# Top-k threshold search: new split of the counting between the two engines, a new scratch target for the scalar engine's count, and score masking for later heads moved inside the search rounds

A Trainium2 kernel in raw Bass, reviewed for correctness before it was run.

## The reference

~~~python
import math
import jax, jax.numpy as jnp
from jax import lax
import numpy as np
D_MODEL = 1024
BATCH = 1
SEQ = 2048
DEPTH = 1
PLE_DIM = 256
HEAD_DIM = 64
ATTN_HEADS = 8
KV_HEADS = 2
ATTN_WIDTH = ATTN_HEADS * HEAD_DIM
IDX_HEADS = 4
IDX_DIM = 64
TOPK_MAX = 256
Q_BLOCK = 128
POOL_WINDOWS = (2, 4, 8, 16)
POOL_GROUPS = len(POOL_WINDOWS)
POOL_WIDTH = D_MODEL - ATTN_WIDTH
POOL_GROUP_DIM = POOL_WIDTH // POOL_GROUPS
MIX_WIDTH = ATTN_WIDTH + POOL_WIDTH
D_FF = 4 * D_MODEL
ROPE_THETA = 500000.0
ROT_DIM = HEAD_DIM // 4
EPS = 1e-6
ATTN_SCALE = HEAD_DIM ** -0.5
IDX_SCALE = IDX_DIM ** -0.5
IN_WIDTHS = (ATTN_HEADS * HEAD_DIM,
             KV_HEADS * HEAD_DIM,
             KV_HEADS * HEAD_DIM,
             IDX_HEADS * IDX_DIM,
             IDX_DIM,
             IDX_HEADS,
             POOL_WIDTH)
IN_WIDTH = sum(IN_WIDTHS)
IN_SPLITS = tuple(int(v) for v in np.cumsum(IN_WIDTHS)[:-1])
kernel_name = "hybrid_dsa_pool_parallel_block"
def rmsnorm(x, g):
    xf = x.astype(jnp.float32)
    y = xf * lax.rsqrt(jnp.mean(xf * xf, axis=-1, keepdims=True) + EPS)
    return (y * g.astype(jnp.float32)).astype(x.dtype)
def rope_tables(positions):
    inv_freq = ROPE_THETA ** (-jnp.arange(0, ROT_DIM, 2, dtype=jnp.float32) / ROT_DIM)
    ang = positions.astype(jnp.float32)[..., None] * inv_freq
    return jnp.cos(ang)[:, :, None, :], jnp.sin(ang)[:, :, None, :]
def rope_partial(x, cos, sin):
    half = ROT_DIM // 2
    x1, x2, rest = x[..., :half], x[..., half:ROT_DIM], x[..., ROT_DIM:]
    c, s = cos.astype(x.dtype), sin.astype(x.dtype)
    return jnp.concatenate([x1 * c - x2 * s, x2 * c + x1 * s, rest], axis=-1)
def dsa_attention(q, k, v, q_idx, k_idx, w_idx):
    B, S, H, Dh = q.shape
    G = k.shape[2]
    R = H // G
    n_keep = min(TOPK_MAX, S // 4)
    nb = S // Q_BLOCK
    key_pos = jnp.arange(S)
    q_pos = key_pos.reshape(nb, Q_BLOCK)
    gather = jax.vmap(lambda table, idx: table[idx])
    def to_blocks(a):
        return a.reshape((B, nb, Q_BLOCK) + a.shape[2:]).swapaxes(0, 1)
    def block(args):
        qb, qib, wb, tq = args
        logits = jnp.einsum('bqhd,bsd->bqhs', qib, k_idx).astype(jnp.float32) * IDX_SCALE
        score = jnp.einsum('bqh,bqhs->bqs', wb.astype(jnp.float32), jax.nn.relu(logits))
        causal = key_pos[None, :] <= tq[:, None]
        score = jnp.where(causal[None], score, -jnp.inf)
        _, sel = lax.top_k(score, n_keep)
        valid = sel <= tq[None, :, None]
        kg = gather(k, sel)
        vg = gather(v, sel)
        qg = qb.reshape(B, Q_BLOCK, G, R, Dh)
        s = jnp.einsum('bqgrd,bqkgd->bqgrk', qg, kg).astype(jnp.float32) * ATTN_SCALE
        s = jnp.where(valid[:, :, None, None, :], s, -jnp.inf)
        pr = jax.nn.softmax(s, axis=-1).astype(vg.dtype)
        o = jnp.einsum('bqgrk,bqkgd->bqgrd', pr, vg)
        return o.reshape(B, Q_BLOCK, H * Dh)
    out = lax.map(block, (to_blocks(q), to_blocks(q_idx), to_blocks(w_idx), q_pos))
    return out.swapaxes(0, 1).reshape(B, S, H * Dh)
def pool_mixer(u, w_grp, scale):
    B, S, C = u.shape
    ug = u.reshape(B, S, POOL_GROUPS, POOL_GROUP_DIM)
    csum = jnp.cumsum(ug.astype(jnp.float32), axis=1)
    t = jnp.arange(S)
    means = []
    for g, w in enumerate(POOL_WINDOWS):
        cg = csum[:, :, g]
        lag = jnp.pad(cg, ((0, 0), (w, 0), (0, 0)))[:, :S]
        cnt = jnp.minimum(t + 1, w).astype(jnp.float32)[None, :, None]
        means.append((cg - lag) / cnt)
    mean = jnp.stack(means, axis=2)
    r = (mean - ug.astype(jnp.float32)).astype(u.dtype)
    y = jnp.einsum('bsgc,gcd->bsgd', r, w_grp)
    return y.reshape(B, S, C) * scale
def setup_inputs(seed: int = 0) -> dict:
    key = jax.random.key(seed)
    ks = jax.random.split(key, 20)
    f32 = jnp.float32
    def nrm(k, shape, fan_in):
        return jax.random.normal(k, shape, f32) * (fan_in ** -0.5)
    def gain(k, n):
        return 1.0 + 0.05 * jax.random.normal(k, (DEPTH, n), f32)
    x = jax.random.normal(ks[0], (BATCH, SEQ, D_MODEL), f32)
    p = jax.random.normal(ks[1], (DEPTH, BATCH, SEQ, PLE_DIM), f32)
    offset = jax.random.randint(ks[2], (BATCH, 1), 0, 4096, dtype=jnp.int32)
    positions = (offset + jnp.arange(SEQ, dtype=jnp.int32)[None, :]).astype(jnp.int32)
    return {
        "x": x,
        "p": p,
        "positions": positions,
        "g_mix_pre": gain(ks[3], D_MODEL),
        "w_in": nrm(ks[4], (DEPTH, D_MODEL, IN_WIDTH), D_MODEL),
        "w_pool": nrm(ks[5], (DEPTH, POOL_GROUPS, POOL_GROUP_DIM, POOL_GROUP_DIM), POOL_GROUP_DIM),
        "pool_scale": 1.0 + 0.1 * jax.random.normal(ks[6], (DEPTH, POOL_WIDTH), f32),
        "w_o": nrm(ks[7], (DEPTH, MIX_WIDTH, D_MODEL), MIX_WIDTH),
        "g_mix_post": gain(ks[8], D_MODEL),
        "g_mlp_pre": gain(ks[9], D_MODEL),
        "w_up": nrm(ks[10], (DEPTH, D_MODEL, D_FF), D_MODEL),
        "w_down": nrm(ks[11], (DEPTH, D_FF, D_MODEL), D_FF),
        "g_mlp_post": gain(ks[12], D_MODEL),
        "w_ple_gate": nrm(ks[13], (DEPTH, D_MODEL, D_MODEL), D_MODEL),
        "w_ple_proj": nrm(ks[14], (DEPTH, PLE_DIM, D_MODEL), PLE_DIM),
        "g_ple_post": gain(ks[15], D_MODEL),
    }
def reference(x, p, positions, g_mix_pre, w_in, w_pool, pool_scale, w_o, g_mix_post,
              g_mlp_pre, w_up, w_down, g_mlp_post, w_ple_gate, w_ple_proj, g_ple_post):
    B, S, _ = x.shape
    cos, sin = rope_tables(positions)
    h = x
    for i in range(DEPTH):
        hn = rmsnorm(h, g_mix_pre[i])
        z = hn @ w_in[i]
        zq, zk, zv, zqi, zki, zw, zp = jnp.split(z, IN_SPLITS, axis=-1)
        q = rope_partial(zq.reshape(B, S, ATTN_HEADS, HEAD_DIM), cos, sin)
        k = rope_partial(zk.reshape(B, S, KV_HEADS, HEAD_DIM), cos, sin)
        v = zv.reshape(B, S, KV_HEADS, HEAD_DIM)
        qi = rope_partial(zqi.reshape(B, S, IDX_HEADS, IDX_DIM), cos, sin)
        ki = rope_partial(zki.reshape(B, S, 1, IDX_DIM), cos, sin)[:, :, 0]
        wi = zw * (IDX_HEADS ** -0.5)
        attn_out = dsa_attention(q, k, v, qi, ki, wi)
        pool_out = pool_mixer(zp, w_pool[i], pool_scale[i])
        mix = jnp.concatenate([attn_out, pool_out], axis=-1) @ w_o[i]
        h = h + rmsnorm(mix, g_mix_post[i])
        hn = rmsnorm(h, g_mlp_pre[i])
        m = jnp.square(jax.nn.relu(hn @ w_up[i])) @ w_down[i]
        h = h + rmsnorm(m, g_mlp_post[i])
        gate = jax.nn.sigmoid(h @ w_ple_gate[i])
        e = p[i] @ w_ple_proj[i]
        h = h + rmsnorm(gate * e, g_ple_post[i])
    return h
_drawn_inputs = setup_inputs
def setup_inputs(seed=0):
    import zlib
    import numpy as np
    out = dict(_drawn_inputs(seed))
    spreads = {}
    factors = {}
    for name, (base, spread) in spreads.items():
        noise = np.random.default_rng([zlib.crc32(name.encode()), seed]).standard_normal(out[name].shape)
        drawn = base * np.exp(spread * noise) if base else spread * noise
        out[name] = __import__('jax').numpy.asarray(drawn.astype(out[name].dtype))
    for name, factor in factors.items():
        out[name] = (out[name] * factor).astype(out[name].dtype)
    return out
~~~

## The kernel before

This version passed the check below.

Parts that the change does not touch are left out, as marked.

~~~python
from contextlib import ExitStack
import numpy as np
import concourse.bass as bass
from concourse import mybir
P = 128
F32 = mybir.dt.float32
F32R = mybir.dt.float32r
I32 = mybir.dt.int32
ALU = mybir.AluOpType
ACT = mybir.ActivationFunctionType
AX_X = mybir.AxisListType.X
HEAD = 64
Q_HEADS = 8
KV_HEADS = 2
IDX_HEADS = 4
KEEP = 256
WINDOWS = (2, 4, 8, 16)
HALO = 16
ROT_HALF = 8
THETA = 500000.0
EPS = 1e-6
MASKED = -1.0e30
LEAST = -3.0e38
ROUND = 12582912.0
TWO_PI = (6.28125, 1.9340515136718750e-3, 2 * np.pi - 6.28125 - 1.9340515136718750e-3)
PI_SAFE = 3.1415925
TILES = 16
STEPS = [(0, 1, P, 2 * P)] + [(i, 2, P * (i + 2), P * (i + 3)) for i in range(1, TILES - 1, 2)] + [(TILES - 1, 1, TILES * P, 0)]
def blocks_of(keys):
    tiles = keys // P
    n = -(-tiles // 4)
    cuts = [tiles * b // n * P for b in range(n + 1)]
    return [(lo, hi - lo) for lo, hi in zip(cuts, cuts[1:])]
ROUNDS = 32
PICK = 1 + 4 * ROUNDS + 8
ROUND_CUTS = (0, 5, 6, 10, 14, 18, 22, 27, 32, 32, 32)
def counted_by_act(keys):
    return keys // P // 2 * P
class Count:
    def __init__(self, per_group):
        self.per = per_group
        self.before = [sum(per_group[g] * STEPS[g][1] for g in range(n)) for n in range(len(STEPS))]
    def at(self, g, t, k):
        return self.before[g] + t * self.per[g] + k
def hybrid_block(nc, x, p, positions, g_mix_pre, w_in, w_pool, pool_scale, w_o, g_mix_post,
                 g_mlp_pre, w_up, w_down, g_mlp_post, w_ple_gate, w_ple_proj, g_ple_post, out):
    S, D = x.shape[1], x.shape[2]
    T = S // P
    K = D // P
    W_IN = w_in.shape[2]
    FF = w_up.shape[2]
    PLE = p.shape[3]
    KP = PLE // P
    G = len(WINDOWS)
    Z_A, Z_B = 512, 1024
    Z_POOL = W_IN - G * P
    Z_C = Z_POOL - Z_B
    CH = 512
    CT = CH // P
    NCH = S // CH
    FT = FF // P
    QUARTERS = 4
    QF = FT // QUARTERS
    PIECES = 2 * FT
    AHEAD = 3
    ZB = Q_HEADS + IDX_HEADS + 2 * (KV_HEADS + 1)
    NQ = Q_HEADS + IDX_HEADS
    assert (S, D, T, K, FT) == (2048, 1024, 16, 8, 32) and Z_C == HEAD + IDX_HEADS
    h2_dram = nc.dram_tensor("h2_scratch", [S, D], F32, kind="Internal").ap()
    hnT_dram = nc.dram_tensor("hnT_scratch", [P, K, S], F32, kind="Internal").ap()
    q_dram = nc.dram_tensor("q_scratch", [S, NQ * HEAD], F32, kind="Internal").ap()
    pool_dram = nc.dram_tensor("pool_scratch", [P, G, S], F32, kind="Internal").ap()
    with ExitStack() as ctx:
        def alloc(stack):
            return lambda name, shape, dt=F32: stack.enter_context(nc.sbuf_tensor(name, shape, dt))
        def sem(name):
            return ctx.enter_context(nc.semaphore(name))
        bank = ctx.enter_context(nc.psum_tensor("bank", [P, 8, 512], F32))
# ... lines 79 to 118 left out
        wo_sb = sbB("wo_sb", [P, K, D])
        score = sbB("score", [P, S])
        work = sbB("work", [P, S])
        probs = sbB("probs", [P, 3, S])
        relu = sbB("relu", [P, 2, 512])
        probsT = sbB("probsT", [P, 2, 512])
        mask = sbB("mask", [P, S])
        kept = sbB("kept", [P, S])
        q_t = sbB("q_t", [P, NQ, 2, HEAD])
        q_parts = sbB("q_parts", [P, NQ, P], F32R)
# ... lines 129 to 282 left out
        UP = ((0, 1), (4, 5))
        DOWN = (((4, 5, 6, 7), (0, 1, 2, 3)), ((0, 1, 2, 3), (4, 5, 6, 7)))
        HN = 4
        KS = K // HN
        def split4(ap):
            return ap.rearrange("p (a b) -> p a b", b=P)
        def rounds_of(part):
            return range(ROUND_CUTS[part], ROUND_CUTS[part + 1])
        def piece_width(p):
# ... lines 292 to 304 left out
        def _(sp):
# ... lines 306 to 363 left out
            def step_traffic(i, g, first, first_tail=False):
# ... lines 365 to 367 left out
                for e in range(2):
                    heads = q_dram[bass.ts(i, P), 0:Q_HEADS * HEAD].rearrange("p (a d) -> p a d", d=HEAD)
                    sp.dma_start(q_t[:, 0:Q_HEADS, e, :], heads).then_inc(q_ld, 16)
                if top_blocks[g]:
                    for e in range(2):
                        heads = q_dram[bass.ds(P * i + P, P), Q_HEADS * HEAD:].rearrange("p (a d) -> p a d", d=HEAD)
                        sp.dma_start(q_t[:, Q_HEADS:, e, :], heads).then_inc(qi_ld, 16)
                if not first:
                    tail_traffic(i - 1, first_tail)
# ... lines 377 to 430 left out
        def _(pool):
# ... lines 432 to 452 left out
            MIXER_STEPS = 10
            def mixer(i, first):
# ... lines 455 to 457 left out
                W = HALO + P
# ... lines 459 to 501 left out
            for g, (i0, n, _, _) in enumerate(STEPS):
# ... lines 503 to 507 left out
                if g < 2 or n == 1:
                    for t in range(n):
                        attn_step(t)
                else:
                    with pool.Fori(0, n) as t:
                        attn_step(t)
# ... lines 514 to 520 left out
        def _(act):
            act.wait_ge(turns_rdy, 1)
            nc.scalar.activation(trig[:], turns[:], ACT.Sin).then_inc(trig_rdy, 1)
            def evacuate_z(i, u, stored):
                zb = zs[:, u, :, :]
                if stored is not None:
                    act.wait_ge(q_st[u], stored)
                act.wait_ge(za_ps, i + 1)
                nc.scalar.activation(zb[:, 0:8, :], bank[:, 2, :].rearrange("p (a d) -> p a d", d=HEAD),
                                     ACT.Copy, scale=HEAD ** -0.5).then_inc(za_ev, 1)
                act.wait_ge(zb_ps, i + 1)
                nc.scalar.copy(zb[:, 12:16, :].rearrange("p (a e) d -> p a e d", e=2), twice(bank[:, 3, 0:128])).then_inc(zb_ev, 1)
# ... lines 533 to 536 left out
                nc.scalar.activation(w_idx[:, i, :], bank[:, 4, HEAD:Z_C], ACT.Copy,
                                     scale=HEAD ** -0.5 * IDX_HEADS ** -0.5).then_inc(zc_ev, 1)
            def evacuate_pool(i, first):
                act.wait_ge(zp_ps, i + 1)
                if not first:
                    act.wait_ge(mixer_step, 10 * i)
                nc.scalar.copy(zp[:, :, HALO:], split4(bank[:, 5, :])).then_inc(zp_ev, 1)
# ... lines 544 to 547 left out
            def step(i, u, x_round, stored, first=False, last=False):
                if not first:
                    evacuate_k(i - 1)
                if not last:
                    act.wait_ge(xT_ps, i + 1)
                    act.wait_ge(x_ld[1 - u], x_round)
                    nc.scalar.activation(xn[:], x_in[:, 1 - u, :], ACT.Square, scale=float(D) ** -0.5,
                                         accum_out=ss[:, 1 - u:2 - u]).then_inc(ss_rdy, 1)
                evacuate_z(i, u, stored)
                evacuate_pool(i, first)
            act.wait_ge(x_ld[0], 16)
            nc.scalar.activation(xn[:], x_in[:, 0, :], ACT.Square, scale=float(D) ** -0.5,
                                 accum_out=ss[:, 0:1]).then_inc(ss_rdy, 1)
            step(0, 0, 16, None, first=True)
            step(1, 1, 32, None)
            with act.Fori(0, (T - 4) // 2) as ii:
                step(2 * ii + 2, 0, 16 * ii + 32, 16 * ii + 16)
                step(2 * ii + 3, 1, 16 * ii + 48, 16 * ii + 16)
            step(T - 2, 0, 8 * T, 8 * T - 16)
            step(T - 1, 1, None, 8 * T - 16, last=True)
            evacuate_k(T - 1)
            def split_queries(i, indexer):
                if indexer:
                    act.wait_ge(qiT_ps, i)
                    nc.scalar.copy(q_parts[:, Q_HEADS:, :], split4(bank[:, 2, :])).then_inc(qi_hi, 1)
                act.wait_ge(qT_ps, i + 1)
                for n in range(2):
                    nc.scalar.copy(q_parts[:, 4 * n:4 * n + 4, :], split4(bank[:, 5 + n, :])).then_inc(q_hi, 1)
            def idx_relu(g, t):
                n = 0
                for o, w in blocks_of(STEPS[g][3]):
                    for h in range(IDX_HEADS):
                        act.wait_ge(idx_ps, idx_n.at(g, t, n + 1))
                        if n >= 2:
                            act.wait_ge(score_step, score_n.at(g, t, n - 1))
                        nc.scalar.activation(relu[:, n % 2, 0:w], bank[:, n % 2, 0:w], ACT.Relu).then_inc(relu_rdy, 1)
                        n += 1
            def count_below(g, t, rounds):
                if not top_blocks[g]:
                    return
                n = counted_by_act(STEPS[g][3])
                for k in rounds:
                    act.wait_ge(pick_step, pick_n.at(g, t, 1 + 4 * k))
                    if k > 0:
                        act.wait_ge(below_rdy, round_n.at(g, t, k))
                    nc.scalar.activation(relu[:].rearrange("p a b -> p (a b)")[:, 0:n], score[:, 0:n], ACT.Sign, scale=-1.0,
                                         bias=threshold[:].bitcast(F32), accum_out=below[:]).then_inc(below_rdy, 1)
            def evacuate_oT(i):
                act.wait_ge(oT_ps, i + 1)
                nc.scalar.copy(mixT_t[:, 0:4, :], split4(bank[:, 5, :])).then_inc(mixT_rdy, 1)
            def tail_sums(i):
                for n in range(2):
                    act.wait_ge(wo_ps, i + 1)
                    nc.scalar.activation(hn2_t[:, n * 512:(n + 1) * 512], bank[:, n, :], ACT.Square,
                                         scale=float(D) ** -0.5, accum_out=ssB[:, n:n + 1]).then_inc(ssB_rdy, 1)
            def tail_norm(i):
                act.wait_ge(h2_step, 3 * i + 3)
                nc.scalar.activation(hn2_t[:], h2_t[:], ACT.Square, scale=float(D) ** -0.5,
                                     accum_out=ssB[:, 2:3]).then_inc(ssB_rdy, 1)
            def exp(g, i, h):
                act.wait_ge(negmax_rdy, Q_HEADS * i + h + 1)
                span = probs[:, h % 3, 0:STEPS[g][2]]
                nc.scalar.activation(span, span, ACT.Exp, bias=neg_max[:, h:h + 1],
                                     accum_out=denom[:, h:h + 1]).then_inc(exp_rdy, 1)
            def attend(g, t, i):
                blks = blocks_of(STEPS[g][2])
                nb = len(blks)
                for h in range(Q_HEADS):
                    rounds = rounds_of(2 + h)
                    for b, (o, w) in enumerate(blks):
                        m = h * nb + b
                        act.wait_ge(pT_ps, head_n.at(g, t, m + 1))
                        if m >= 2:
                            act.wait_ge(pv_ps, head_n.at(g, t, m - 1))
                        nc.scalar.copy(probsT[:, m % 2, 0:w], bank[:, 5 + m % 2, 0:w]).then_inc(pT_ev, 1)
                        if b == min(1, nb - 1) and h + 1 < Q_HEADS:
                            exp(g, i, h + 1)
                        if b >= 1 or nb == 1:
                            parts, part = max(nb - 1, 1), max(b - 1, 0)
                            count_below(g, t, rounds[len(rounds) * part // parts:len(rounds) * (part + 1) // parts])
                    if h == 0 and g > 0:
                        tail_norm(i - 1)
            def attn_step(g, t, i):
# ... lines 631 to 635 left out
                exp(g, i, 0)
                count_below(g, t, rounds_of(0))
                if g > 0:
                    tail_sums(i - 1)
                count_below(g, t, rounds_of(1))
                attend(g, t, i)
            for g, (i0, n, _, _) in enumerate(STEPS):
                if g < 2 or n == 1:
                    for t in range(n):
                        attn_step(g, t, i0 + t)
                else:
                    with act.Fori(0, n) as t:
                        attn_step(g, t, i0 + t)
# ... lines 649 to 651 left out
            def mlp_chunk(c, first):
                def split(p):
                    if p >= PIECES:
                        return
                    act.wait_ge(raw_ld[p // 2 % 2], 16 * (PIECES // 4 * c + p // 4 + 1))
                    if p >= 4 or not first:
                        act.wait_ge(piece_used, PIECES * c + p - 3)
                    nc.scalar.copy(w_hi[:, p % 4, :].rearrange("p (k f) -> p k f", f=piece_width(p)), raw_piece(p)).then_inc(w_hi_rdy, 1)
# ... lines 660 to 669 left out
                for q in range(QUARTERS):
                    for f in range(QF):
                        split(2 * QF * q + f + AHEAD)
                        F = QF * q + f
                        act.wait_ge(piece_used, PIECES * c + 2 * QF * q + f + 1)
                        if F >= 2 or not first:
                            act.wait_ge(hid_step, 2 * (FT * c + F - 1))
                        nc.scalar.activation(square[:, f % 2, :], bank[:, UP[q % 2][f % 2], :], ACT.Relu).then_inc(relu2_step, 1)
# ... lines 678 to 687 left out
                for a in range(CT):
# ... lines 689 to 694 left out
                    for n in range(2):
                        act.wait_ge(ge_rdy, 2 * i + n + 1)
                        nc.scalar.activation(junk[:, n * 512:(n + 1) * 512], sig[:, n * 512:(n + 1) * 512], ACT.Square,
                                             scale=float(D) ** -0.5, accum_out=ssC[:, CT + n:CT + n + 1]).then_inc(ssC_rdy, 1)
                    act.wait_ge(out_step, 2 * i + 2)
                    act.dma_start(out[0, bass.ts(i, P), :], out_t[:]).then_inc(out_st, 16)
# ... lines 701 to 704 left out
        def _(dve):
# ... lines 706 to 713 left out
            link(nc.vector.tensor_tensor(angle[:], over(pos_f[:], ROT_HALF),
                                         freq[:].unsqueeze(1).to_broadcast([P, T, ROT_HALF]), ALU.mult))
            for n, (quarter, shift) in enumerate(((0.0, 0.0), (0.25, float(np.pi / 2)))):
                link(nc.vector.tensor_scalar(turns[:, n], angle[:], float(1 / (2 * np.pi)), quarter, ALU.mult, ALU.add))
                link(nc.vector.tensor_scalar(turns[:, n], turns[:, n], ROUND, None, ALU.add))
                link(nc.vector.tensor_scalar(turns[:, n], turns[:, n], -ROUND, None, ALU.add))
                rest = angle[:]
                for part in TWO_PI:
                    link(nc.vector.scalar_tensor_tensor(out=trig[:, n], in0=turns[:, n], scalar=float(-part), in1=rest,
                                                        op0=ALU.mult, op1=ALU.add))
                    rest = trig[:, n]
                link(nc.vector.tensor_scalar(turns[:, n], trig[:, n], shift, None, ALU.add))
                link(nc.vector.tensor_scalar(turns[:, n], turns[:, n], PI_SAFE, -PI_SAFE, ALU.min, ALU.max))
            nc.vector.tensor_copy(rot[:, 0, 0:1, 0:1], turns[:, 0, 0:1, 0:1]).then_inc(turns_rdy, 1)
            def norm(i, u):
                dve.wait_ge(ss_rdy, i + 1)
                nc.vector.tensor_scalar(ms[:, u:u + 1], ss[:, u:u + 1], EPS, None, ALU.add).then_inc(ms_rdy, 1)
                dve.wait_ge(rstd_rdy, i + 1)
                nc.vector.tensor_scalar(xn[:], x_in[:, u, :], rstd[:, u:u + 1], None, ALU.mult).then_inc(xn_rdy, 1)
            def evacuate_hnT(i):
                dve.wait_ge(xT_ps, i + 1)
# ... lines 735 to 746 left out
            def rope(i, u):
# ... lines 748 to 752 left out
                sin, cos = (trig[:, n, i, :].unsqueeze(1).to_broadcast([P, ZB, ROT_HALF]) for n in range(2))
                for n, (a, b) in enumerate(((x1, cos), (x2, sin), (x2, cos), (x1, sin))):
                    nc.vector.tensor_tensor(rot[:, n], a, b, ALU.mult).then_inc(rot_step, 1)
                dve.wait_ge(rot_step, 6 * i + 4)
                nc.vector.tensor_tensor(x1, rot[:, 0], rot[:, 1], ALU.subtract).then_inc(rot_step, 1)
                nc.vector.tensor_tensor(x2, rot[:, 2], rot[:, 3], ALU.add).then_inc(rot_step, 1)
            def step(i, u, first, last):
                evacuate_hnT(i)
                if not first:
                    evacuate_k(i - 1)
                    evacuate_y(i - 1)
                if not last:
                    norm(i + 1, 1 - u)
                rope(i, u)
# ... lines 767 to 771 left out
                step(2 * ii + 2, 0, False, False)
                step(2 * ii + 3, 1, False, False)
            step(T - 2, 0, False, False)
            step(T - 1, 1, False, True)
            evacuate_k(T - 1)
            evacuate_y(T - 1)
            def weigh_scores(g, t, i):
                keys = STEPS[g][3]
                n = 0
                for o, w in blocks_of(keys):
                    for h in range(IDX_HEADS):
                        dve.wait_ge(relu_rdy, idx_n.at(g, t, n + 1))
                        dst, wh = score[:, o:o + w], w_idx[:, i, h:h + 1]
                        if h == 0:
                            nc.vector.tensor_scalar(dst, relu[:, n % 2, 0:w], wh, None, ALU.mult).then_inc(score_step, 1)
                        else:
                            dve.wait_ge(score_step, score_n.at(g, t, n))
                            nc.vector.scalar_tensor_tensor(out=dst, in0=relu[:, n % 2, 0:w], scalar=wh, in1=dst,
                                                           op0=ALU.mult, op1=ALU.add).then_inc(score_step, 1)
                        n += 1
                dve.wait_ge(score_step, score_n.at(g, t, n))
                last = score[:, keys - 2 * P:keys]
                nc.vector.tensor_tensor(last, last, causal[:, bass.ds(P - P * t, 2 * P)], ALU.add).then_inc(score_step, 1)
                dve.wait_ge(score_step, score_n.at(g, t, n + 1))
            def search(g, t, rounds):
                if not top_blocks[g]:
                    return
                keys = STEPS[g][3]
                n = counted_by_act(keys)
                limit = threshold[:].bitcast(F32)
                def at(k):
                    return pick_n.at(g, t, k)
                for k in rounds:
                    if k == 0:
                        nc.vector.memset(threshold[:], 0).then_inc(pick_step, 1)
                    dve.wait_ge(pick_step, at(1 + 4 * k))
                    if k > 0:
                        nc.vector.tensor_scalar(next_tried[:], threshold[:], 2 ** (31 - k) // 2, None,
                                                ALU.bitwise_xor).then_inc(pick_step, 1)
                    nc.vector.tensor_scalar(work[:, n:keys], score[:, n:keys], limit, n / 2 - KEEP, ALU.is_ge, ALU.add,
                                            accum_out=at_least[:]).then_inc(pick_step, 1)
                    dve.wait_ge(pick_step, at(2 + 4 * k + (k > 0)))
                    dve.wait_ge(below_rdy, round_n.at(g, t, k + 1))
                    nc.vector.scalar_tensor_tensor(out=too_few[:], in0=below[:], scalar=0.5, in1=at_least[:],
                                                   op0=ALU.mult, op1=ALU.is_gt).then_inc(pick_step, 1)
                    dve.wait_ge(pick_step, at(3 + 4 * k + (k > 0)))
                    if k == 0:
                        nc.vector.tensor_scalar(flip[:], too_few[:], -1.0, None, ALU.mult).then_inc(pick_step, 1)
                        dve.wait_ge(pick_step, at(4))
                        nc.vector.tensor_scalar(threshold[:], flip[:], 1 << 30, None, ALU.bitwise_xor).then_inc(pick_step, 1)
                    else:
                        nc.vector.scalar_tensor_tensor(out=threshold[:], in0=too_few[:], scalar=31 - k, in1=next_tried[:],
                                                       op0=ALU.logical_shift_left, op1=ALU.bitwise_xor).then_inc(pick_step, 1)
            def settle(g, t):
                keys = STEPS[g][3]
                dve.wait_ge(pick_step, pick_n.at(g, t, 1 + 4 * ROUNDS))
                nc.vector.tensor_scalar(work[:, 0:keys], score[:, 0:keys], threshold[:].bitcast(F32), 0.0, ALU.is_gt, ALU.add,
                                        accum_out=above[:]).then_inc(pick_step, 1)
                nc.vector.tensor_scalar(next_up[:], flip[:], 2.0, 1.0, ALU.mult, ALU.add).then_inc(pick_step, 1)
                dve.wait_ge(pick_step, pick_n.at(g, t, 3 + 4 * ROUNDS))
                nc.vector.scalar_tensor_tensor(out=toggled[:], in0=above[:], scalar=float(KEEP), in1=next_up[:],
                                               op0=ALU.is_ge, op1=ALU.mult).then_inc(pick_step, 1)
            def select(g, t):
                keys = STEPS[g][3]
                base = 4 + 4 * ROUNDS
                limit = threshold[:].bitcast(F32)
                dve.wait_ge(raised, raised_n.at(g, t, 1))
                nc.vector.tensor_scalar(work[:, 0:keys], score[:, 0:keys], limit, 0.0, ALU.is_gt, ALU.add,
                                        accum_out=above[:]).then_inc(pick_step, 1)
                dve.wait_ge(pick_step, pick_n.at(g, t, base + 1))
                nc.vector.tensor_scalar(work[:, 0:keys], score[:, 0:keys], limit, None, ALU.is_equal).then_inc(pick_step, 1)
                dve.wait_ge(pick_step, pick_n.at(g, t, base + 2))
                nc.vector.tensor_tensor_scan(kept[:, 0:keys], work[:, 0:keys], work[:, 0:keys], above[:],
                                             ALU.add, ALU.max).then_inc(pick_step, 1)
                dve.wait_ge(pick_step, pick_n.at(g, t, base + 3))
                nc.vector.scalar_tensor_tensor(out=work[:, 0:keys], in0=kept[:, 0:keys], scalar=float(KEEP), in1=work[:, 0:keys],
                                               op0=ALU.is_gt, op1=ALU.mult).then_inc(pick_step, 1)
            def write_mask(g, t):
                keys = STEPS[g][3]
                base = 8 + 4 * ROUNDS
                dve.wait_ge(pick_step, pick_n.at(g, t, base))
                nc.vector.scalar_tensor_tensor(out=work[:, 0:keys], in0=score[:, 0:keys], scalar=threshold[:].bitcast(F32),
                                               in1=work[:, 0:keys], op0=ALU.is_lt, op1=ALU.add).then_inc(pick_step, 1)
                dve.wait_ge(pick_step, pick_n.at(g, t, base + 1))
                nc.vector.tensor_scalar(mask[:, 0:keys], work[:, 0:keys], MASKED, None, ALU.mult).then_inc(mask_rdy, 1)
            def residual(i):
                dve.wait_ge(ssB_rdy, 3 * i + 2)
                nc.vector.tensor_scalar(msB[:, 0:1], ssB[:, 0:1], ssB[:, 1:2], EPS, ALU.add, ALU.add).then_inc(msB_rdy, 1)
                dve.wait_ge(rstdB_rdy, 2 * i + 1)
                dve.wait_ge(h2_st, 16 * i)
                for n in range(2):
                    cols = slice(n * 512, (n + 1) * 512)
                    nc.vector.scalar_tensor_tensor(out=h2_t[:, cols], in0=bank[:, n, :], scalar=rstdB[:, 0:1],
                                                   in1=g_post_row[:, cols], op0=ALU.mult, op1=ALU.mult).then_inc(h2_step, 1)
                dve.wait_ge(h2_step, 3 * i + 2)
                dve.wait_ge(tail_ld, 32 * i + 32)
                nc.vector.tensor_tensor(h2_t[:], h2_t[:], x_t[:], ALU.add).then_inc(h2_step, 1)
            def normalise(i):
                dve.wait_ge(ssB_rdy, 3 * i + 3)
                nc.vector.tensor_scalar(msB[:, 1:2], ssB[:, 2:3], EPS, None, ALU.add).then_inc(msB_rdy, 1)
                dve.wait_ge(rstdB_rdy, 2 * i + 2)
                nc.vector.tensor_scalar(hn2_t[:], h2_t[:], rstdB[:, 1:2], None, ALU.mult).then_inc(hn2_rdy, 1)
            def evacuate_hn2T(i):
                dve.wait_ge(hn2T_ps, i + 1)
                dve.wait_ge(hn2T_st, 16 * i)
                for n in range(2):
                    nc.vector.tensor_tensor(hn2T_t[:, 4 * n:4 * n + 4, :], split4(bank[:, n, :]),
                                            over(g_mlp_col[:, 4 * n:4 * n + 4], P), ALU.mult).then_inc(hn2T_rdy, 1)
            def mask_head(g, t, i, h):
                blks = blocks_of(STEPS[g][2])
                nb = len(blks)
                dve.wait_ge(pT_ps, head_n.at(g, t, max(h - 2, 0) * nb))
                for b, (o, w) in enumerate(blks):
                    m = h * nb + b
                    dve.wait_ge(s_ps, head_n.at(g, t, m + 1))
                    dve.nop(nofuse=True)
                    nc.vector.tensor_tensor_reduce(out=probs[:, h % 3, o:o + w], in0=bank[:, 2 + m % 3, 0:w],
                                                   in1=mask[:, o:o + w], scale=1.0, scalar=LEAST, op0=ALU.add,
                                                   op1=ALU.max, accum_out=block_max[:, h % 2, b:b + 1]).then_inc(masked_s, 1)
                dve.wait_ge(masked_s, head_n.at(g, t, (h + 1) * nb))
                nc.vector.tensor_reduce(neg_max[:, h:h + 1], block_max[:, h % 2, 0:nb], AX_X, ALU.max,
                                        negate=True).then_inc(negmax_rdy, 1)
            def outputs(g, t, i):
                dve.wait_ge(pv_ps, head_n.at(g, t, head_n.per[g]))
                nc.vector.reciprocal(inv_denom[:], denom[:]).then_inc(invden_rdy, 1)
                dve.wait_ge(invden_rdy, i + 1)
                nc.vector.tensor_tensor(o_sb[:], bank[:, 7, :].rearrange("p (h d) -> p h d", d=HEAD),
                                        over(inv_denom[:], HEAD), ALU.mult).then_inc(o_rdy, 1)
            def split_queries(i, indexer):
                low = slice(P // 2, P)
                if indexer:
                    dve.wait_ge(qi_hi, i)
                    part = q_parts[low, Q_HEADS:, :]
                    nc.vector.tensor_tensor(part, split4(bank[low, 2, :]), part.bitcast(F32), ALU.subtract).then_inc(qi_lo, 1)
                dve.wait_ge(q_hi, 2 * i + 2)
                for n in range(2):
                    part = q_parts[low, 4 * n:4 * n + 4, :]
                    nc.vector.tensor_tensor(part, split4(bank[low, 5 + n, :]), part.bitcast(F32), ALU.subtract).then_inc(q_lo, 1)
            def attn_step(g, t, i):
                picking = top_blocks[g] > 0
                split_queries(i, picking)
                if picking:
                    weigh_scores(g, t, i + 1)
                mask_head(g, t, i, 0)
                mask_head(g, t, i, 1)
                search(g, t, rounds_of(0))
                if g > 0:
                    residual(i - 1)
                search(g, t, rounds_of(1))
                for h in range(Q_HEADS):
                    if h + 2 < Q_HEADS:
                        mask_head(g, t, i, h + 2)
                    if picking and h == Q_HEADS - 2:
                        settle(g, t)
                        select(g, t)
                    if h == 2 and g > 0:
                        evacuate_hn2T(i - 1)
                    search(g, t, rounds_of(2 + h))
                    if h == 0 and g > 0:
                        normalise(i - 1)
                if picking:
                    write_mask(g, t)
                elif STEPS[g][3]:
                    nc.vector.tensor_copy(mask[:, 0:2 * P], causal[:, 0:2 * P]).then_inc(mask_rdy, 1)
                outputs(g, t, i)
            dve.wait_ge(mixer_step, 10 * T)
            dve.wait_ge(const_rdy, sum(WINDOWS) - G + 2)
            dve.wait_ge(q_st[0], 8 * T)
            dve.wait_ge(q_st[1], 8 * T)
            dve.wait_ge(pool_st, 16 * T)
            dve.wait_ge(wo_ld, 16 * (K + 1))
            nc.vector.memset(mask[:], MASKED).then_inc(mask_rdy, 1)
            dve.wait_ge(mask_rdy, 1)
            nc.vector.tensor_copy(mask[:, 0:P], causal[:, P:2 * P]).then_inc(mask_rdy, 1)
            dve.wait_ge(mask_rdy, 2)
            for g, (i0, n, _, _) in enumerate(STEPS):
                if g < 2 or n == 1:
                    for t in range(n):
                        attn_step(g, t, i0 + t)
                        dve.wait_ge(mask_rdy, min(i0 + t + 3, T + 1))
                else:
                    with dve.Fori(0, n) as t:
                        attn_step(g, t, i0 + t)
# ... lines 955 to 960 left out
            def mlp_chunk(c, first):
                def split(p):
                    if p >= PIECES:
                        return
                    dve.wait_ge(w_hi_rdy, PIECES * c + p + 1)
                    out_p, hi_p = (w[:, p % 4, :].rearrange("p (k f) -> p k f", f=piece_width(p)) for w in (w_lo, w_hi))
                    nc.vector.tensor_tensor(out_p, raw_piece(p), hi_p.bitcast(F32), ALU.subtract).then_inc(w_lo_rdy, 1)
                def evacuate_down(q, half):
# ... lines 969 to 972 left out
                    for a in range(CT):
                        dst, src = y[:, a, 512 * half:512 * (half + 1)], bank[:, DOWN[q % 2][half][a], :]
                        if q == 0:
                            nc.vector.tensor_copy(dst, src).then_inc(down_ev, 1)
                        else:
                            nc.vector.tensor_tensor(dst, dst, src, ALU.add).then_inc(down_ev, 1)
                split(0)
# ... lines 980 to 984 left out
                for p in range(1, AHEAD):
                    split(p)
                if not first:
                    dve.wait_ge(out_st, 16 * CT * c)
                for q in range(QUARTERS):
                    for f in range(QF):
# ... lines 991 to 993 left out
                        F = QF * q + f
# ... lines 995 to 1005 left out
                for a in range(CT):
                    i = CT * c + a
                    dve.wait_ge(ssC_rdy, 3 * CT * c + a + 1)
                    nc.vector.tensor_scalar(msC[:, a:a + 1], ssC[:, a:a + 1], EPS, None, ALU.add).then_inc(msC_rdy, 1)
                for a in range(CT):
                    i = CT * c + a
# ... lines 1012 to 1039 left out
        def _(pe):
# ... lines 1041 to 1115 left out
            def index(g, t, i):
# ... lines 1117 to 1119 left out
                for o, w in blocks_of(STEPS[g][3]):
                    for h in range(IDX_HEADS):
                        if n >= 2:
                            pe.wait_ge(relu_rdy, idx_n.at(g, t, n - 1))
                        exact_product(bank[:, n % 2, 0:w], Q_HEADS + h, 2, o, w).then_inc(idx_ps, 1)
                        n += 1
                pe.wait_ge(relu_rdy, idx_n.at(g, t, n))
# ... lines 1127 to 1137 left out
            def transpose_hn2(i):
                pe.wait_ge(hn2_rdy, i + 1)
                transposes((0, 1), hn2_t, hn2T_ps)
            def scores(g, t, h, early=None):
                blks = blocks_of(STEPS[g][2])
                if h >= Q_HEADS:
                    return
                for b, (o, w) in enumerate(blks):
# ... lines 1146 to 1148 left out
                    if m >= 3:
                        pe.wait_ge(masked_s, head_n.at(g, t, m - 2))
                    exact_product(bank[:, 2 + m % 3, 0:w], h, h // (Q_HEADS // KV_HEADS), o, w).then_inc(s_ps, 1)
            def attend(g, t, i):
                keys = STEPS[g][2]
                blks = blocks_of(keys)
                nb = len(blks)
                def weigh(h, b):
                    o, w = blks[b]
                    m = h * nb + b
                    kv = h // (Q_HEADS // KV_HEADS)
                    pe.wait_ge(pT_ev, head_n.at(g, t, m + 1))
                    for a in range(w // P):
                        kt = o // P + a
# ... lines 1163 to 1166 left out
                for h in range(Q_HEADS):
                    for b, (o, w) in enumerate(blks):
                        if b == 0:
                            pe.wait_ge(exp_rdy, Q_HEADS * i + h + 1)
                        m = h * nb + b
                        if m >= 2:
                            pe.wait_ge(pT_ev, head_n.at(g, t, m - 1))
                        for a in range(w // P):
                            last = nc.tensor.transpose(bank[:, 5 + m % 2, a * P:(a + 1) * P],
                                                       probs[:, h % 3, o + a * P:o + (a + 1) * P], ident[:])
                        last.then_inc(pT_ps, 1)
                        if b == 0:
                            scores(g, t, h + 2, early=False)
# ... lines 1180 to 1271 left out
_INS = ["x", "p", "positions", "g_mix_pre", "w_in", "w_pool", "pool_scale", "w_o", "g_mix_post",
        "g_mlp_pre", "w_up", "w_down", "g_mlp_post", "w_ple_gate", "w_ple_proj", "g_ple_post"]
def kernel(**inputs):
# ... lines 1275 to 1278 left out
    for name in _INS:
        a = np.ascontiguousarray(inputs[name])
        arrays[f"in_{name}"] = a
        args.append(nc.dram_tensor(f"in_{name}", a.shape, mybir.dt.from_np(a.dtype), kind="ExternalInput").ap())
    shape = arrays["in_x"].shape
    args.append(nc.dram_tensor("out_h", shape, F32, kind="ExternalOutput").ap())
# ... lines 1285 to 1288 left out
~~~

## The change

The change shortens the attention steps by rebalancing the threshold search. About nine sixteenths of the key tiles, rounded up, are now counted on the scalar engine, whose discarded sign output goes to `kept` because it no longer fits in `relu`. The vector engine fills its wait for the scalar engine's count with useful work: the masking of head `h + 2` is cut into blocks and spread over the rounds searched during head `h`, between a round's own count and the wait on `below_rdy`.

~~~diff
--- before.py
+++ after.py
@@ -34,9 +34,9 @@
 ROUNDS = 32
 PICK = 1 + 4 * ROUNDS + 8
 ROUND_CUTS = (0, 5, 6, 10, 14, 18, 22, 27, 32, 32, 32)
 def counted_by_act(keys):
-    return keys // P // 2 * P
+    return -(-keys // P * 9 // 16) * P
 class Count:
     def __init__(self, per_group):
         self.per = per_group
         self.before = [sum(per_group[g] * STEPS[g][1] for g in range(n)) for n in range(len(STEPS))]
@@ -589,9 +589,9 @@
                 for k in rounds:
                     act.wait_ge(pick_step, pick_n.at(g, t, 1 + 4 * k))
                     if k > 0:
                         act.wait_ge(below_rdy, round_n.at(g, t, k))
-                    nc.scalar.activation(relu[:].rearrange("p a b -> p (a b)")[:, 0:n], score[:, 0:n], ACT.Sign, scale=-1.0,
+                    nc.scalar.activation(kept[:, 0:n], score[:, 0:n], ACT.Sign, scale=-1.0,
                                          bias=threshold[:].bitcast(F32), accum_out=below[:]).then_inc(below_rdy, 1)
             def evacuate_oT(i):
                 act.wait_ge(oT_ps, i + 1)
                 nc.scalar.copy(mixT_t[:, 0:4, :], split4(bank[:, 5, :])).then_inc(mixT_rdy, 1)
@@ -792,10 +792,12 @@
                 dve.wait_ge(score_step, score_n.at(g, t, n))
                 last = score[:, keys - 2 * P:keys]
                 nc.vector.tensor_tensor(last, last, causal[:, bass.ds(P - P * t, 2 * P)], ALU.add).then_inc(score_step, 1)
                 dve.wait_ge(score_step, score_n.at(g, t, n + 1))
-            def search(g, t, rounds):
+            def search(g, t, rounds, beside=None):
                 if not top_blocks[g]:
+                    if beside is not None:
+                        mask_head(g, t, *beside)
                     return
                 keys = STEPS[g][3]
                 n = counted_by_act(keys)
                 limit = threshold[:].bitcast(F32)
@@ -809,8 +811,11 @@
                         nc.vector.tensor_scalar(next_tried[:], threshold[:], 2 ** (31 - k) // 2, None,
                                                 ALU.bitwise_xor).then_inc(pick_step, 1)
                     nc.vector.tensor_scalar(work[:, n:keys], score[:, n:keys], limit, n / 2 - KEEP, ALU.is_ge, ALU.add,
                                             accum_out=at_least[:]).then_inc(pick_step, 1)
+                    if beside is not None:
+                        n_b, part = len(blocks_of(STEPS[g][2])), k - rounds[0]
+                        mask_head(g, t, *beside, range(n_b * part // len(rounds), n_b * (part + 1) // len(rounds)))
                     dve.wait_ge(pick_step, at(2 + 4 * k + (k > 0)))
                     dve.wait_ge(below_rdy, round_n.at(g, t, k + 1))
                     nc.vector.scalar_tensor_tensor(out=too_few[:], in0=below[:], scalar=0.5, in1=at_least[:],
                                                    op0=ALU.mult, op1=ALU.is_gt).then_inc(pick_step, 1)
@@ -876,22 +881,27 @@
                 dve.wait_ge(hn2T_st, 16 * i)
                 for n in range(2):
                     nc.vector.tensor_tensor(hn2T_t[:, 4 * n:4 * n + 4, :], split4(bank[:, n, :]),
                                             over(g_mlp_col[:, 4 * n:4 * n + 4], P), ALU.mult).then_inc(hn2T_rdy, 1)
-            def mask_head(g, t, i, h):
+            def mask_head(g, t, i, h, which=range(4)):
                 blks = blocks_of(STEPS[g][2])
                 nb = len(blks)
-                dve.wait_ge(pT_ps, head_n.at(g, t, max(h - 2, 0) * nb))
-                for b, (o, w) in enumerate(blks):
+                if 0 in which:
+                    dve.wait_ge(pT_ps, head_n.at(g, t, max(h - 2, 0) * nb))
+                for b in which:
+                    if b >= nb:
+                        continue
+                    o, w = blks[b]
                     m = h * nb + b
                     dve.wait_ge(s_ps, head_n.at(g, t, m + 1))
                     dve.nop(nofuse=True)
                     nc.vector.tensor_tensor_reduce(out=probs[:, h % 3, o:o + w], in0=bank[:, 2 + m % 3, 0:w],
                                                    in1=mask[:, o:o + w], scale=1.0, scalar=LEAST, op0=ALU.add,
                                                    op1=ALU.max, accum_out=block_max[:, h % 2, b:b + 1]).then_inc(masked_s, 1)
-                dve.wait_ge(masked_s, head_n.at(g, t, (h + 1) * nb))
-                nc.vector.tensor_reduce(neg_max[:, h:h + 1], block_max[:, h % 2, 0:nb], AX_X, ALU.max,
-                                        negate=True).then_inc(negmax_rdy, 1)
+                if nb - 1 in which:
+                    dve.wait_ge(masked_s, head_n.at(g, t, (h + 1) * nb))
+                    nc.vector.tensor_reduce(neg_max[:, h:h + 1], block_max[:, h % 2, 0:nb], AX_X, ALU.max,
+                                            negate=True).then_inc(negmax_rdy, 1)
             def outputs(g, t, i):
                 dve.wait_ge(pv_ps, head_n.at(g, t, head_n.per[g]))
                 nc.vector.reciprocal(inv_denom[:], denom[:]).then_inc(invden_rdy, 1)
                 dve.wait_ge(invden_rdy, i + 1)
@@ -918,16 +928,14 @@
                 if g > 0:
                     residual(i - 1)
                 search(g, t, rounds_of(1))
                 for h in range(Q_HEADS):
-                    if h + 2 < Q_HEADS:
-                        mask_head(g, t, i, h + 2)
                     if picking and h == Q_HEADS - 2:
                         settle(g, t)
                         select(g, t)
                     if h == 2 and g > 0:
                         evacuate_hn2T(i - 1)
-                    search(g, t, rounds_of(2 + h))
+                    search(g, t, rounds_of(2 + h), (i, h + 2) if h + 2 < Q_HEADS else None)
                     if h == 0 and g > 0:
                         normalise(i - 1)
                 if picking:
                     write_mask(g, t)
~~~

## The check

The check is the build for the chip, then a run in the instruction-level simulator with its race detector on. The run must end, and the outputs must be finite and agree with the reference within bounds. The ways it can end:

A. it passes
B. a data race: two accesses to the same memory (SBUF, PSUM or DRAM) that nothing orders, a PSUM bank conflict among them
C. a semaphore race: a wait that different increments can meet, or an increment or clear that is not ordered with a wait and can change what the wait sees
D. deadlock or hang: instructions wait on each other for ever, whether the build finds the cycle, the simulator stops, or the run times out
E. NaN or inf turns up in an output or on the way
F. wrong values: finite, but they differ from the reference by more than the check allows
G. a read of memory that was never written or still holds another tile's data, or an access out of bounds
H. the build refuses the kernel: no space, an operand or instruction that the hardware rules do not allow, or a check of the builder such as low-precision accumulation
I. the chip stops the program with an error

## The review, before the run

**Split arithmetic.** `-(-keys // P * 9 // 16) * P` parses as the ceiling of 9/16 of the tiles, times P. For 4, 6, 8, 10, 12, 14 and 16 tiles it gives 3, 4, 5, 6, 7, 8 and 9, so `work[:, n:keys]` is never empty. At 2 tiles it would give 2 and an empty slice. The branch `elif STEPS[g][3]:` that copies `causal` only makes sense if step 0 does not pick, so that case is closed. The test `0.5*below > at_least`, seeded with `n / 2 - KEEP`, stays exact for any multiple of 128.

**`kept` as scratch.** The largest n is 1152, which exceeds the 1024 elements of `relu` but fits `[P, S]`. The vector engine's scan writes `kept` after it has waited on `below_rdy` for round 31. The next step's round 0 on the scalar engine waits for `pick_n.at(g, t, 1)`. Each step makes 1 + 128 + 3 + 4 + 1 = 137 increments, so that wait covers the last read in `select`. This is safe.

**Scalars of the search.** `below`, `at_least` and `threshold` keep their waits, and `mask_head` touches none of them. `block_max` and `probs` are still used in order on the vector engine. The `pT_ps` wait is kept at block 0. `masked_s` and `negmax_rdy` totals are unchanged, because the ranges cover every block exactly once.

**Order among engines.** This is the risk, because masking now sits behind count waits. During head `h`, three engines interact:
- The tensor engine transposes block (h,0), then runs `scores(g, t, h + 2, early=False)`, and only then transposes (h,1).
- Each score block from m = 3 on waits with `pe.wait_ge(masked_s, head_n.at(g, t, m - 2))`.
- With nb above 1, the scalar engine runs the first rounds of the part only at `b >= 1`, after waiting for `pT_ps` of (h,1).
- The vector engine masks its share of head `h + 2`, then waits for `below_rdy` of that round.

With nb of 1 to 3, the last score block of head `h + 2` needs at most all masks of head `h + 1`. Those are finished in the previous iteration, so these steps run.

With nb = 4 in a step that searches (13 and 15 tiles, steps starting at i = 11 and 13), block 3 has m = 4(h+2)+3. It needs 4(h+2)+1 masks, so block (h+2, 0) must already be masked.

For h = 0 to 3 the part has four rounds. Round 0 of the part masks `range(0, 4*1//4)`, which is block 0, before the wait. This also runs.

For h = 4, `rounds_of(6)` is 22 to 26, five rounds. The first share is `range(4*0//5, 4*1//5)`, which is empty. The following cycle results:
- The vector engine, in round 22, masks nothing and waits for `below_rdy` of round 22.
- The scalar engine counts round 22 at head 4, b = 1 (`rounds[0:5*1//3]`), after `pT_ps` reaches 18.
- The tensor engine must first issue score block m = 27, which waits for `masked_s` to reach 25, the mask of (6,0).
- The vector engine masks (6,0) only in round 23.

None of the three can move. Previously all of `mask_head(h + 2)` ran before the search, so this cycle did not exist.

The hidden lines of `scores` decide what `early` selects. The name suggests that early blocks are issued sooner and that `early=False` issues the remainder. Either way block 3 would be out before (h,1) is transposed. Only a later `early=True` call holding block 3 would break the cycle.

**Second doubtful order.** `evacuate_hn2T(i - 1)` now precedes the masking of head 4. If the tensor engine transposes `hn2` after the scores of head 4, that gives another cycle at nb = 4. The placement is not shown.

**Least trust:** the share formula `n_b * part // len(rounds)` when a part has five rounds and there are four blocks.

A 0.07, B 0.03, C 0.01, D 0.85, E 0.005, F 0.02, G 0.005, H 0.01, I 0.00

Forecast: D

## The result

The version deadlocked.

~~~text
DeadlockException: Deadlock detected!
simulate(): machine quiescent with 42 timeline(s) still parked — deadlock:
  core 0 I-11502: parked on SemWait { wait: SyncWait { sync_type: semaphore, id: 148, ant_name: Some("below_rdy"), wait_mode: sem_ge_reg, wait_value: None, wait_reg: Some("DVE_tmp_11499") }, receive_overhead_ns: 7 }
  core 0 I-11504: parked on DeviceAcquire { device: Engine { engine: DVE, component: WAIT_STAGE }, role: OTHER, parts: DeviceParts { mask: 65535, mode: 0 } }
  core 0 I-1355: parked on SemWait { wait: SyncWait { sync_type: semaphore, id: 147, ant_name: Some("pick_step"), wait_mode: sem_ge_reg, wait_value: None, wait_reg: Some("Pool_tmp_1352") }, receive_overhead_ns: 35 }
  core 0 I-1356: parked on DeviceAcquire { device: Engine { engine: Pool, component: WAIT_STAGE }, role: OTHER, parts: DeviceParts { mask: 65535, mode: 0 } }
  core 0 I-16989: parked on DeviceAcquire { device: Engine { engine: PE, component: WAIT_STAGE }, role: OTHER, parts: DeviceParts { mask: 65535, mode: 0 } }
  core 0 I-16989: parked on SemWait { wait: SyncWait { sync_type: semaphore, id: 152, ant_name: Some("masked_s"), wait_mode: sem_ge_reg, wait_value: None, wait_reg: Some("PE_tmp_16986") }, receive_overhead_ns: 29 }
  core 0 I-16990: parked on DeviceAcquire { device: Engine { engine: PE, component: WAIT_STAGE }, role: OTHER, parts: DeviceParts { mask: 65535, mode: 0 } }
  core 0 I-16992: parked on DeviceAcquire { device: Engine { engine: PE, component: WAIT_STAGE }, role: OTHER, parts: DeviceParts { mask: 65535, mode: 0 } }
  core 0 I-16993: parked on DeviceAcquire { device: Engine { engine: PE, component: WAIT_STAGE }, role: OTHER, parts: DeviceParts { mask: 65535, mode: 0 } }
  core 0 I-16994: parked on DeviceAcquire { device: Engine { engine: PE, component: WAIT_STAGE }, role: OTHER, parts: DeviceParts { mask: 65535, mode: 0 } }
  core 0 I-16996: parked on DeviceAcquire { device: Engine { engine: PE, component: WAIT_STAGE }, role: OTHER, parts: DeviceParts { mask: 65535, mode: 0 } }
  core 0 I-16997: parked on DeviceAcquire { device: Engine { engine: PE, component: WAIT_STAGE }, role: OTHER, parts: DeviceParts { mask: 65535, mode: 0 } }
  core 0 I-16998: parked on DeviceAcquire { device: Engine { engine: PE, component: WAIT_STAGE }, role: OTHER, parts: DeviceParts { mask: 65535, mode: 0 } }
  core 0 I-17005: parked on DeviceAcquir
~~~

## The repair

A later version passed the same check. Against the failing version:

~~~diff
--- before.py
+++ after.py
@@ -808,19 +808,19 @@
                         nc.vector.memset(threshold[:], 0).then_inc(pick_step, 1)
                     dve.wait_ge(pick_step, at(1 + 4 * k))
                     if k > 0:
                         nc.vector.tensor_scalar(next_tried[:], threshold[:], 2 ** (31 - k) // 2, None,
                                                 ALU.bitwise_xor).then_inc(pick_step, 1)
                     nc.vector.tensor_scalar(work[:, n:keys], score[:, n:keys], limit, n / 2 - KEEP, ALU.is_ge, ALU.add,
                                             accum_out=at_least[:]).then_inc(pick_step, 1)
                     if beside is not None:
                         n_b, part = len(blocks_of(STEPS[g][2])), k - rounds[0]
-                        mask_head(g, t, *beside, range(n_b * part // len(rounds), n_b * (part + 1) // len(rounds)))
+                        mask_head(g, t, *beside, range(-(-n_b * part // len(rounds)), -(-n_b * (part + 1) // len(rounds))))
                     dve.wait_ge(pick_step, at(2 + 4 * k + (k > 0)))
                     dve.wait_ge(below_rdy, round_n.at(g, t, k + 1))
                     nc.vector.scalar_tensor_tensor(out=too_few[:], in0=below[:], scalar=0.5, in1=at_least[:],
                                                    op0=ALU.mult, op1=ALU.is_gt).then_inc(pick_step, 1)
                     dve.wait_ge(pick_step, at(3 + 4 * k + (k > 0)))
                     if k == 0:
                         nc.vector.tensor_scalar(flip[:], too_few[:], -1.0, None, ALU.mult).then_inc(pick_step, 1)
                         dve.wait_ge(pick_step, at(4))
                         nc.vector.tensor_scalar(threshold[:], flip[:], 1 << 30, None, ALU.bitwise_xor).then_inc(pick_step, 1)
~~~

## Why

The fault is the share formula in `search`:

`mask_head(g, t, *beside, range(n_b * part // len(rounds), n_b * (part + 1) // len(rounds)))`

Floors push the shares towards the end. When a part has more rounds than the head has blocks, the first round's share is empty. That round still goes on to `dve.wait_ge(below_rdy, round_n.at(g, t, k + 1))` before any block of head `h + 2` has been masked.

The round counts come from `ROUND_CUTS`. Heads 0 to 3 search four rounds each. Heads 4 and 5 search five each (22 to 26 and 27 to 31). Steps with 13 or 15 key tiles have `nb = 4`. Four blocks over four rounds give one block per round. Four blocks over five rounds give none, then blocks 0, 1, 2 and 3.

The position at head 4 with `nb = 4`, counted within one trip of the step:

- **Vector engine.** Heads 0 to 5 are masked, so `masked_s` stands at 24. Round 22 does its own count, masks nothing, and waits on `below_rdy`. Block (6,0) comes only in round 23, later in its code.
- **Scalar engine.** At head 4, b = 0, it counts nothing, because `if b >= 1 or nb == 1:` is false. At b = 1 it first waits for `pT_ps` to reach 18. Only after that does it count `rounds[0:5 // 3]`, which is round 22.
- **Tensor engine.** It transposes (4,0), taking `pT_ps` to 17. It then runs `scores(g, t, h + 2, early=False)` for head 6, whose blocks are 24 to 27. Block 27 waits with `pe.wait_ge(masked_s, head_n.at(g, t, m - 2))`, which is 25. The transposes of (4,1) come after that call.

So the vector engine waits for the scalar engine, the scalar engine for the tensor engine, and the tensor engine for a mask that stands later in the vector engine's code. The message shows two of these: the vector engine parked on `below_rdy` and the tensor engine on `masked_s`. The Pool engine parked on `pick_step` looks like a victim. The text is cut off before any line for the scalar engine.

With `nb` of 1 to 3, the last score block of head `h + 2` needs at most all masks of head `h + 1`, which are already done. Late masks do not close this cycle there.

The repair replaces both floors with ceilings. The first share then always holds block 0, because `ceil(n_b / len(rounds))` is at least 1. For four blocks in five rounds the shares become 0, 1, 2, 3 and none. `masked_s` reaches 25 before the wait on `below_rdy`, block 27 is issued, (4,1) is transposed, and round 22 is counted. This cures the cycle rather than silencing the check. For four rounds and four blocks the two formulas agree. With fewer blocks the repair only moves masks earlier.

The nine-sixteenths split and the use of `kept` as scratch are not altered by the repair, and that version passed, so they play no part. The same holds for `evacuate_hn2T(i - 1)` standing before the masking of head 4: the vector engine was parked on `below_rdy`, not on `hn2T_ps`.

The evidence does not settle the trip, since the waits compare against registers. By the code, the first place is the step at i = 11, head 4. The lines in `scores` that use `early` are left out. That they issue block 27 inside this call is inferred from the tensor engine's park on `masked_s`.

## On a chip

By the code, a chip would hang as well: the three engines run separate in-order streams here, and each semaphore wait can be met only by an instruction behind another of the waits. The Trainium skill's page on debugging hangs lists an unsatisfiable set of semaphore waits among the causes of a hang, which would end in the execution timeout. No chip run is shown.

## The review in hindsight

The forecast was right, and so was the mechanism. The deciding step was to stop treating the shares as a general formula and put in the five rounds of `rounds_of(6)`: "The first share is `range(4*0//5, 4*1//5)`, which is empty." Setting the need of block m = 27, 25 masks, against the masking of (6,0) only in round 23 then closed the cycle through `pT_ps` 18 and `below_rdy`. Separating `nb` of 1 to 3 from `nb = 4`, and four rounds from five, kept the claim from covering steps that run.

The second suspicion, `evacuate_hn2T(i - 1)` before the masking of head 4, was rightly left open, because the tensor engine's placement of that transpose is among the lines left out. The park on `below_rdy` and the passing repair, which keeps that order, show that it was not the cause. There is no real flaw in the part that led to the forecast.

## What to carry to other kernels

When work that another engine needs is moved behind a wait, list which of its pieces must be done before that wait can be met, and check that they stand ahead of it in code order. When pieces are spread over rounds by integer division, compute the first share for every pair of counts: floors leave it empty whenever rounds outnumber pieces, and ceilings do not. Be sure to include the largest block count with the longest part, since here only four blocks with five rounds closed the cycle.
